# A change to a kernel

A Trainium2 kernel in raw Bass. Each change is traced through the code before it is run; then its result is given, and at the end why.

## The inputs

From the reference program:

~~~python
D_MODEL = 1024
BATCH = 1
SEQ = 512
DEPTH = 2
GRID_W = 64
CTX_LEN = 256
Q_BLOCK = 128
EPS = 1e-6
ROPE_BASE = 10000.0
H_A = 8
Q_LORA = 384
KV_LORA = 256
NOPE_A = 64
ROPE_A = 32
V_A = 64
H_B = 4
DH_B = 64
V_B = 2 * DH_B
D_FF = 2816
CONV_W = 3
QKV_B = H_B * 2 * DH_B
IN_W = Q_LORA + KV_LORA + ROPE_A + 3 * QKV_B + 2 * D_MODEL
A_HEADS = 8
HEAD_DIM = 64
A_WIDTH = A_HEADS * HEAD_DIM
IDX_HEADS = 4
IDX_DIM = 64
TOPK_MAX = 256
ATTN_SCALE = HEAD_DIM ** -0.5
IDX_SCALE = (IDX_DIM ** -0.5) * (IDX_HEADS ** -0.5)
ROPE_THETA = 500000.0
ROT_DIM = HEAD_DIM // 4
B_HEADS = 4
B_DK = 32
B_DV = 64
B_KWIDTH = B_HEADS * B_DK
B_VWIDTH = B_HEADS * B_DV
GATE_RANK = 16
GATE_TAU = 16.0
CHUNK = 64
POOL_WINDOWS = (2, 4, 8, 16)
C_GROUPS = 4
C_GROUP_DIM = 64
C_WIDTH = C_GROUPS * C_GROUP_DIM
MIX_WIDTH = A_WIDTH + B_VWIDTH + C_WIDTH
IN_WIDTH = sum(SPLIT_SIZES)
CONV_WIDTH = 3
_drawn_inputs = setup_inputs
def setup_inputs(seed=0):
    out = dict(first_inputs(seed))
    for name, value in second_inputs(seed + 1).items():
        if name != "x":
            out[name + "_2"] = value
    return out
def setup_inputs(seed=0):
    import zlib
    import numpy as np
    out = dict(_drawn_inputs(seed))
    spreads = {}
    factors = {'g_mix': 5.568,
     'g_ffn': 3.047,
     'g_q': 8.0,
     'g_kv': 8.0,
     'lam_q1': 4.593,
     'lam_k1': 4.801,
     'lam_q2': 4.577,
     'lam_k2': 5.167,
     'g_sub': 4.843,
     'conv_b': 4.653,
     'b_gate_2': 8.0,
     'gla_norm_g_2': 5.886,
     'norm2_g_2': 2.749,
     'conv_b_2': 6.677,
     'final_norm_g_2': 2.842}
    for name, (base, spread) in spreads.items():
        noise = np.random.default_rng([zlib.crc32(name.encode()), seed]).standard_normal(out[name].shape)
        drawn = base * np.exp(spread * noise) if base else spread * noise
        out[name] = __import__('jax').numpy.asarray(drawn.astype(out[name].dtype))
    for name, factor in factors.items():
        out[name] = (out[name] * factor).astype(out[name].dtype)
    return out
~~~

## The kernel

This version passes the check below. Parts that the changes do not touch are left out, as marked.

~~~python
import math
import numpy as np
import concourse.bass as bass
import concourse.mybir as mybir
from concourse.alu_op_type import AluOpType as ALU
P = 128
D = 1024
DC = D // P
CTX, SEQ = 256, 512
TOK = CTX + SEQ
LAYERS = 2
EPS = 1e-6
H_A, NOPE, ROPE_A, V_A = 8, 64, 32, 64
QK_A = NOPE + ROPE_A
Q_LORA, KV_LORA = 384, 256
H_B, DH_B = 4, 64
# ... lines 17 to 37 left out
ACC_BANKS = 4
# ... lines 39 to 62 left out
LORA_SLABS, UP_A_SLABS = 6, H_A // 2 + 1 + 1
# ... lines 64 to 69 left out
APART = CTX + 2
# ... lines 71 to 78 left out
ADA_SLOTS = (16, 3, 2, 4)
# ... lines 80 to 86 left out
class Count:
    def __init__(self, n=0):
        self.n, self.i, self.per = n, None, 0
    def add(self, k=1):
        self.n += k
        return self
    def now(self, back=0, times=1):
        v = (self.n - back) * times
        return v if self.i is None else self.i * (self.per * times) + v
# ... lines 96 to 112 left out
def groups_of(l):
    return [(0, CTX), (CTX, SEQ)] if l == 0 else [(CTX, SEQ)]
BOTH = [(0, CTX), (CTX, SEQ)]
LAT = [(CTX, SEQ)]
def roped(tiles):
    events, pending = [], None
    for name, groups, rope in tiles:
        events += [("gemm", name, g) for g in groups]
        if pending is not None:
            events.append(("rot", pending, None))
        pending = name if rope else None
    if pending is not None:
# ... lines 125 to 129 left out
def up_events(l):
    return (roped([(("q", h), groups_of(l), True) for h in range(H_A)])
            + [("gemm", ("kn", j), g) for j in range(H_A // 2) for g in BOTH])
def diff_events(l):
    return roped([(("dq", m), groups_of(l), True) for m in range(H_B)]
                 + [(("dk", m), BOTH, True) for m in range(H_B)])
# ... lines 136 to 140 left out
IN2_PLAIN = (plain("qb") + indexed(1) + plain("kb", ("rb", 0)) + indexed(2) + plain(("rb", 1), ("uc", 0), ("uc", 1))
             + indexed(3) + plain("gl"))
IN2_ROPED = roped([((name, m), LAT, True) for name in ("qa", "ka") for m in range(HEADS * HD // P)])
INDEX_ROTS, IN2_ROTS = 3, 3 + 2 * HEADS * HD // P
def items_a(l, heads):
# ... lines 146 to 152 stand in the diff
        top = [16512]
        def sb(name, shape, dt=F32, at=None):
            n = 4 * int(np.prod(shape[1:]))
            n = -(-n // 32) * 32
            if at is None:
# ... lines 158 to 184 left out
        M = 48
        qA = ph("qA", M, [P, H_A, TOK])
        cq = ph("cq", M + 24, [P, 3, TOK])
        cq_hl = ph("cq_hl", M + 33, [P, 2, 3, TOK], F32R)
        kA = ph("kA", M + 24, [P, H_A, TOK])
        vA = ph("vA", M + 51, [P, TOK // P, H_A * V_A])
# ... lines 191 to 199 left out
        dq = ph("dq", M + 24, [P, H_B, TOK])
        dk = ph("dk", M + 36, [P, H_B, TOK])
        ropeB = ph("ropeB", M + 75, [P, 2, SEQ])
        rotB = [ph(f"rotB{i}", a, [P, SEQ]) for i, a in ((0, M + 79), (1, M + 60))]
        vB = ph("vB", M + 48, [P, TOK // P, H_B * P])
        oB = ph("oB", M + 63, [P, H_B, TOK])
        pB = [ph(f"pB{i}", M + 75 + 3 * i, [P, TOK]) for i in range(4)]
        sumB = [ph(f"sumB{i}", M + 48 + 3 * i, [P, TOK]) for i in range(H_B)]
# ... lines 208 to 213 left out
        sumN = [ph(f"sumN{i}", M + 15 * i, [P, TOK]) for i in range(2)]
        sqN = [ph(f"sqN{i}", M + 3 + 3 * i, [P, TOK]) for i in range(2)]
# ... lines 216 to 269 left out
        def col(name, j=0, w=1, rows=slice(0, P)):
# ... lines 271 to 301 left out
        x_ready = sem("x_ready")
        rot_done = sem("rot_done")
        rope_in = sem("rope_in")
# ... lines 305 to 324 left out
        trig_ready = sem("trig_ready")
        idx_ready = sem("idx_ready")
        relu_ready = sem("relu_ready")
        score_step = sem("score_step")
        pool_ready = sem("pool_ready")
# ... lines 330 to 341 stand in the diff
                sp.dma_start(raw[:, s, :], wstream[bass.ds(turn * RAW_SLOTS + s, 1)].rearrange("a p n -> (a p) n"))\
                    .then_inc(raw_ready[s], 16)
            def reload(turn, s):
                sp.wait_ge(split_done, turn * (2 * RAW_SLOTS) + 2 * (s + 1 - RAW_SLOTS))
                load(turn, s)
            def load_turns(first, end):
                with sp.Fori(first, end) as i:
                    for s in range(RAW_SLOTS):
                        reload(i, s)
            def load_c(group):
                if group:
                    sp.wait_ge(ada_space, group)
                sp.dma_start(ada_c[group][:, :, :], c_in[:, 0:ADA_VECTORS[group], :]).then_inc(c_loaded, 16)
            def load_tile(group, n):
                slots, first = ADA_SLOTS[group], ada_before(group)
                if n >= slots:
                    sp.wait_ge(ada_used, first + n - slots + 1)
                sp.dma_start(ada_t[group][n % slots][:, :], ada_w[first + n]).then_inc(ada_ready[n % slots], 16)
# ... lines 360 to 362 left out
            sp.dma_start(par[:, :], params).then_inc(loaded, 16)
            sp.dma_start(x[:, :, :], x_in).then_inc(loaded, 16)
# ... lines 365 to 378 left out
            for group, first in ((2, DOWN_AT[0]), (3, DOWN_AT[1])):
                load_turns(end // RAW_SLOTS, first // RAW_SLOTS)
                ahead, tiles, n = first + RAW_SLOTS, len(ADA_GROUPS[group]), 0
                end = -(-(ahead + BOTH_DOWN) // RAW_SLOTS) * RAW_SLOTS
                for g in range(first // RAW_SLOTS * RAW_SLOTS, end):
                    reload(g // RAW_SLOTS, g % RAW_SLOTS)
                    if g == ahead:
                        load_c(group)
                    if g >= ahead:
                        for _ in range(min(-(-tiles // BOTH_DOWN), tiles - n)):
                            load_tile(group, n)
# ... lines 390 to 399 stand in the diff
            def split_slab(s, turn, first_use):
                n = turn * RAW_SLOTS + s
                hi, lo = split[:, s % SPLIT_SLOTS, 0, :], split[:, s % SPLIT_SLOTS, 1, :]
                pool.wait_ge(raw_ready[s], turn * 16 + 16)
# ... lines 404 to 415 left out
        def _(pe):
# ... lines 417 to 422 left out
            def open_acc(n):
                res.add()
                if res.n > ACC_BANKS or res.i is not None:
                    pe.wait_ge(acc_taken, res.now(back=ACC_BANKS))
                return ps[:, (res.n - 1) % ACC_BANKS, 0:n]
            def product(o, w, t, a, first, last):
                wh, wl = (w[:, j, t * P:(t + 1) * P] for j in range(2))
                nc.tensor.matmul(o, wh, a[0], start=first, stop=False)
# ... lines 431 to 440 left out
            def rotate(perm, rows, src, after):
                pe.wait_ge(acc_taken, after)
                o = open_acc(SEQ)
                nc.tensor.matmul(o[rows], col(perm, 0, P)[rows, rows], src, start=True, stop=True).then_inc(acc_ready, 1)
            def norm(segs, sums, first_bank=ACC_BANKS, heads=1):
                norms.add()
                if norms.n > 1:
                    pe.wait_ge(var_ready, norms.now(back=1))
                weight = col("ones") if heads == 1 else col("headsum", 0, P)[:, 0:P:DV]
                tiles = [[c0 + t * P for c0, n in groups for t in range(n // P)] for _, groups in segs]
# ... lines 451 to 484 left out
            def first_two(groups, act):
# ... lines 486 to 494 left out
            def project(events, weight, act, perm, rows, src, fresh=False):
                at, w = {}, None
                if fresh:
                    names = [events[0][1], next(n for _, n, _ in events if n != events[0][1])]
                    first = [[g for kind, n, g in events if kind == "gemm" and n == name] for name in names]
# ... lines 500 to 514 left out
            def mla(l):
# ... lines 516 to 568 left out
            def attn_a(l):
                nonlocal transposes
                its = items_a(l, H_A)
                wait_rot()
                def scores(i):
                    h, c, nk = its[i]
                    score_pieces(2 * (i % 2), qA[0:QK_A, h, c:c + P], lambda c0, n: kA[0:QK_A, h, c0:c0 + n], nk)
                def values(i, bank):
                    h, c, nk = its[i]
                    for t in range(nk // P):
                        mm = nc.tensor.matmul(ps[0:V_A, bank, 0:P], vA[:, t, h * V_A:(h + 1) * V_A],
                                              pT[:, t * P:(t + 1) * P], start=t == 0, stop=t == nk // P - 1)
                    return mm
                transposes = lambda i: transpose_tiles(pA[i % 2], its[i][2])
                attend(len(its), scores, values)
            def attn_b(l):
# ... lines 585 to 587 left out
                def scores(i):
                    h, c, nk = its[i]
                    for j in range(2):
                        r = slice(64 * j, 64 * j + 64)
                        if i >= 1:
                            pe.wait_ge(p_ready, maps.now() + 2 * (i - 1) + j + 1)
# ... lines 594 to 603 left out
            maps = Count()
            rots = Count()
            def wait_rot():
                pe.wait_ge(rot_done, rots.now())
            def diff(l):
                project(diff_events(l), lambda name: (0, DC, True, True, (groups_of(l) if name[0] == "dq" else BOTH)[-1]),
                        lambda name: cols(h_hl), lambda name: "perm_b", lambda name: slice(0, P),
                        lambda name: (dq if name[0] == "dq" else dk)[:, name[1], CTX:TOK])
                token_major(h_hl, [t * P for t in range(TOK // P)], 512, 4)
# ... lines 613 to 626 left out
            def mixed(l):
                G = groups_of(l)
                norm([(1, G)] * H_B, sumB, first_bank=0)
                wait_hl(4 + H_B)
# ... lines 631 to 649 left out
            def ffn(n):
                norm([(DC, [(0, n)])], sumN)
                ffn_products(n)
# ... lines 653 to 673 left out
            def ffn_both():
# ... lines 675 to 701 left out
            def in2(l):
                norm([(DC, [(0, SEQ)])], sumN)
                src = {"qa": qa, "ka": ka, "qi": qi}
# ... lines 705 to 719 left out
                nc.tensor.matmul(o, col(f"w_gate{l}", 0, P, slice(0, GATE_RANK)), gl[0:GATE_RANK, :],
                                 start=True, stop=True).then_inc(acc_ready, 1)
                projections(IN2_ROPED)
                rots.add(IN2_ROTS)
            def index_logits(t, h):
                nk = (t + 1) * P
                r = slice(64 * (h % 2), 64 * (h % 2) + 64)
                idx.add()
                pe.wait_ge(rot_done, rots.now() + INDEX_ROTS)
# ... lines 729 to 733 left out
            def gla(l):
# ... lines 735 to 740 left out
                def products(h):
                    r = slice(DK * h, DK * h + DK)
# ... lines 743 to 754 left out
                for h in range(GLA_HEADS):
# ... lines 756 to 762 left out
                    pe.wait_ge(o_taken, outs.now(back=min(h, 1)))
# ... lines 764 to 770 left out
                norm([(1, [(0, SEQ)])] * 2, sumG, heads=2)
            def dsa(l):
                nonlocal transposes
                wait_rot()
                def scores(i):
                    h, t = ITEMS_2[i]
                    r = slice(64 * (h % 2), 64 * (h % 2) + 64)
                    n = maps.now() + i
                    if i >= 4:
                        pe.wait_ge(s_max, maps.now() + i - 3)
# ... lines 781 to 790 left out
                maps.add(len(ITEMS_2))
            def mixed2(l):
                wait_hl(DC)
                with Loop(pe, 2, (slab, 4), (res, 4)):
                    for _ in range(4):
                        gemm(open_slab(), 0, DC, own(mix_hl), (0, SEQ), True)
# ... lines 797 to 833 stand in the diff
            norms, squared, rots, maps, items, outs = (Count() for _ in range(6))
            xs, merges, steps, idx = Count(4), Count(), Count(), Count()
            copy = ACT.Copy
            def take(n, closes, bank=None):
                res.add()
# ... lines 839 to 844 left out
                return ps[:, (res.n - 1) % ACC_BANKS if bank is None else bank, 0:n]
            def bring(dst, src, func=copy, **kw):
                nc.scalar.activation(dst, src, func, **kw).then_inc(acc_taken, 1)
            def step(ins):
# ... lines 849 to 858 stand in the diff
                        dst = ring[squared.n % 2]
                        if squared.n > 2:
                            act.wait_ge(sq_summed, squared.now(back=2))
                    nc.scalar.activation(dst[:, c], src(k), ACT.Square).then_inc(sq_ready, 1)
# ... lines 863 to 866 left out
            def highs(chunks, src, dst, groups, shift=None):
                for k in range(chunks):
                    full.add()
                    act.wait_ge(full_ready, full.now())
                    for g in groups:
                        c = slice(g[0], g[0] + g[1])
                        if shift is None:
                            ins = nc.scalar.activation(dst(k)[:, c], src(k)[:, c], copy)
                        else:
                            ins = nc.scalar.activation(dst(k)[:, c], src(k)[:, c], ACT.Identity, bias=shift(k, g))
                    ins.then_inc(hi_ready, 1)
            def span(groups):
                return slice(groups[0][0], groups[-1][0] + groups[-1][1])
# ... lines 880 to 885 left out
            def evacuate(events, dst, closes, rows, rotbuf, rot_rows, j=0, beside=None):
                for kind, name, g in events:
# ... lines 888 to 894 left out
                    else:
                        o = take(SEQ, False)
                        if j >= 2:
                            act.wait_ge(rot_done, rots.now() + j - 1)
                        r = rot_rows(name)
                        bring(rotbuf[j % 2][r, :], o[r, :])
                        if beside is not None:
                            beside(j)
                        j += 1
            every = lambda name: slice(0, P)
            rope_rows = slice(NOPE, QK_A)
            def mla(l):
                G = groups_of(l)
                act.wait_ge(x_ready, xs.now())
                act.dma_start(ropeA[:, :, :], rope_tab[:, 0:2, :]).then_inc(rope_in, 16)
                squares(lambda k: x[:, k, :], DC, BOTH, sumN[0], sqN)
                roots(TOK // P)
                highs(DC, lambda k: unN[k % 2], lambda k: h_hl[:, 0, k, :], BOTH, lambda k, g: mod[:, l, k, which(g)])
                def dst(name, g):
                    c = slice(g[0], g[0] + g[1])
# ... lines 915 to 918 left out
                squares(lambda k: cq[:, k, span(G)], 3, G, sumN[0], sqN)
                squares(lambda k: ckv[:, k, :], 2, BOTH, sumN[1], sqN)
# ... lines 921 to 924 left out
                for kind, name, g in up_events(l):
                    if kind == "rot":
                        o = take(SEQ, False)
                        if j >= 2:
                            act.wait_ge(rot_done, rots.now() + j - 1)
# ... lines 930 to 932 left out
                    c = slice(g[0], g[0] + g[1])
# ... lines 934 to 937 left out
                    else:
                        o = take(g[1], m == H_A // 2 - 1 and g == LAT[0])
                        nc.scalar.activation(kA[0:NOPE, 2 * m, c], o[0:NOPE, :], copy)
                        bring(kA[0:NOPE, 2 * m + 1, c], o[NOPE:P, :])
                rots.add(2 + H_A)
                act.wait_ge(rot_done, rots.now())
# ... lines 944 to 956 left out
            def attn_a(l):
                its = items_a(l, H_A)
                def exps(i):
                    nk = its[i][2]
                    act.wait_ge(s_max, maps.now() + i + 1)
                    st = stat[:, i % 2, :]
                    nc.scalar.activation(pA[i % 2][:, 0:nk], banks(2 * (i % 2), nk), ACT.Exp, bias=st[:, 0:1],
                                         scale=QK_A ** -0.5, accum_out=st[:, 2:3]).then_inc(p_ready, 1)
                attend(len(its), exps, lambda i: its[i][2], pT)
                maps.add(len(its))
            def attn_b(l):
                its = items_a(l, H_B)
                def exps(i):
                    nk = its[i][2]
                    st = stat[:, i % 2, :]
                    for j in range(2):
                        act.wait_ge(s_max, maps.now() + 2 * i + j + 1)
                        nc.scalar.activation(pB[2 * j + i % 2][:, 0:nk], banks(2 * j, nk), ACT.Exp, bias=st[:, j:j + 1],
                                             scale=DH_B ** -0.5, accum_out=st[:, 2 + j:3 + j]).then_inc(p_ready, 1)
                attend(len(its), exps, lambda i: its[i][2], pT)
                maps.add(2 * len(its))
                outs.add(len(its))
            def diff(l):
                outs.add(len(items_a(l, H_A)))
                act.wait_ge(o_taken, outs.now())
                act.dma_start(ropeB[:, :, :], rope_tab[:, 2:4, :]).then_inc(rope_in, 16)
                for k in range(4):
                    nc.scalar.activation(oA_hl[:, 0, k, span(groups_of(l))], oA[:, k, span(groups_of(l))], copy)\
                        .then_inc(hi_ready, 1)
                if l == 0:
                    silu_c(1)
                evacuate(diff_events(l), lambda name, g: (dq if name[0] == "dq" else dk)[:, name[1], g[0]:g[0] + g[1]],
                         lambda name, g: g == LAT[0], every, rotB, every)
                rots.add(2 * H_B)
                token_major(TOK // P, 512, 4, lambda t: vB[:, t, :])
# ... lines 992 to 995 left out
            def mixed(l):
# ... lines 997 to 1001 left out
                for h in range(H_B):
                    squares(lambda k: oB[:, h, c], 1, G, sumB[h], None)
                roots(H_B * (c.stop - c.start) // P)
                highs(H_B, lambda k: unB[k % 2], lambda k: oB_hl[:, 0, k, :], [(c.start, c.stop - c.start)])
# ... lines 1006 to 1018 left out
                with Loop(act, DC // per, (slab, per), (res, 4), (acc, per * (len(G) - 1)), (xs, 4)) as i:
# ... lines 1020 to 1022 left out
            def which(g):
                return slice(0, 1) if g[0] == CTX else slice(1, 2)
            def residual_term(buf, n, closes, gate):
                xs.add()
                o = take(n, closes)
                act.wait_ge(x_ready, xs.now(back=4))
                dst = buf[(xs.n - 1) % 4][:, 0:n]
                if gate is None:
# ... lines 1031 to 1033 left out
            def ffn(l, n, c0, gate, off=1):
                act.wait_ge(x_ready, xs.now())
                squares(lambda k: x[:, k, c0:c0 + n], DC, [(0, n)], sumN[0], sqN)
                roots(n // P)
                shift = None if gate is None else (lambda k, g: mod[:, l, 3 * DC + k, gate])
                highs(DC, lambda k: unN[k % 2], lambda k: h2[:, 0, k, :], [(0, n)], shift)
                with Loop(act, FC // 2, (slab, 4), (res, 4), (full, 2), (convs, 2)) as i:
                    for j in range(2):
                        full.add()
                        convs.add()
                        act.wait_ge(full_ready, full.now(back=2))
                        bring(ua[j][:, off:n + off], take(n, True))
                        bring(ub[j][:, off:n + off], take(n, True))
# ... lines 1047 to 1051 left out
                with Loop(act, 2, (slab, 12), (res, 4), (xs, 4)) as i:
                    for m in range(4):
                        slab.add(2)
                        residual_term(evd, n, True, None if gate is None else mod[:, l, bass.ds(i * 4 + (5 * DC + m), 1), gate])
            def ffn_both(l):
                act.wait_ge(x_ready, xs.now())
                squares(lambda k: x[:, k, :], DC, BOTH, sumN[0], sqN)
                roots(TOK // P)
                highs(DC, lambda k: unN[k % 2], lambda k: h2w[:, 0, k, :], BOTH, lambda k, g: mod[:, l, 3 * DC + k, which(g)])
                def tile(m, j):
                    full.add()
                    convs.add()
                    act.wait_ge(full_ready, full.now(back=2))
# ... lines 1065 to 1074 left out
                for half in range(2):
                    act.wait_ge(x_ready, xs.now())
# ... lines 1077 to 1081 left out
                    for m in range(DC):
                        for g in BOTH:
                            closes = m == DC - 1 and g == BOTH[-1]
                            if closes:
                                slab.add(BOTH_DOWN - 1)
# ... lines 1087 to 1096 stand in the diff
                    act.wait_ge(ang_ready, 2 * l + j + 1)
                    nc.scalar.activation(table[:, :], table[:, :], ACT.Sin).then_inc(trig_ready, 1)
                dsts = {"qa": qa, "ka": ka, "qi": qi, "rb": rb}
                def dst(name, g):
                    if name[0] == "uc":
# ... lines 1102 to 1107 left out
                def projections(events, j, beside=None):
                    evacuate(events, dst, lambda name, g: True,
                             lambda name: slice(0, GATE_RANK) if name == "gl" else slice(0, P), rot2, every, j, beside)
# ... lines 1111 to 1123 left out
                rots.add(IN2_ROTS)
# ... lines 1125 to 1138 left out
            def gla(l):
                for c in range(2):
                    bring(mix[:, 6 + c, :], take(SEQ, False), ACT.Identity, scale=col(f"pool_scale{l}", c))
                for h in range(GLA_HEADS):
                    heads.add()
                    act.wait_ge(att_ready, heads.now())
                    act.wait_ge(o_ready, outs.now() + max(h - 1, 0))
                    nc.scalar.activation(attT[h % 2][:, 0, P:SEQ], ps[:, 0, 0:3 * P], copy).then_inc(att_off, 1)
                    nc.scalar.activation(attT[h % 2][:, 1, 2 * P:SEQ], ps[:, 1, 0:2 * P], copy)
                    nc.scalar.activation(attT[h % 2][:, 2, 3 * P:SEQ], ps[:, 1, 2 * P:3 * P], copy).then_inc(att_off, 1)
                outs.add(GLA_HEADS)
                act.wait_ge(o_taken, outs.now())
                for k in range(2):
                    squares(lambda _: mix[:, 4 + k, :], 1, [(0, SEQ)], sumG[k], None)
                nc.scalar.activation(silu_r[:, :, :], rb[:, :, :], ACT.Silu).then_inc(silu_done, 1)
                roots(2 * 2 * QT)
            def dsa(l):
                def exps(i):
                    nk = (ITEMS_2[i][1] + 1) * P
                    act.wait_ge(s_max, maps.now() + i + 1)
                    st = stat[:, i % 2, :]
                    nc.scalar.activation(p2[i % 2][:, 0:nk], p2[i % 2][:, 0:nk], ACT.Exp, bias=st[:, 0:1],
                                         scale=HD ** -0.5, accum_out=st[:, 2:3]).then_inc(p_ready, 1)
                attend(len(ITEMS_2), exps, lambda i: (ITEMS_2[i][1] + 1) * P, pT2)
                maps.add(len(ITEMS_2))
                outs.add(len(ITEMS_2))
            def mixed2(l):
                act.wait_ge(o_taken, outs.now())
                act.wait_ge(acc_taken, res.now())
                for k in range(DC):
                    nc.scalar.activation(mix_hl[:, 0, k, :], mix[:, k, :], copy).then_inc(hi_ready, 1)
                with Loop(act, 2, (slab, 4), (res, 4), (xs, 4)):
                    for m in range(4):
                        residual_term(evo2, SEQ, True, None)
            def normed_in_place():
                act.wait_ge(x_ready, xs.now())
                squares(lambda k: x[:, k, CTX:TOK], DC, [(0, SEQ)], sumN[0], sqN)
                roots(QT)
            for l in range(LAYERS):
# ... lines 1178 to 1211 stand in the diff
            items, outs, maps, silus, merges = Count(), Count(), Count(), Count(), Count()
            idx, heads, levels, measured, tables = Count(), Count(), Count(), Count(), Count()
            rots = Count()
            def v(ins):
                vs.add()
                ins.then_inc(v_step, 1)
                dve.wait_ge(v_step, vs.now())
            def span(groups):
                return slice(groups[0][0], groups[-1][0] + groups[-1][1])
            def inverse(segs, sums, ring, heads=1):
                for j, (K, groups, _) in enumerate(segs):
                    sqs.add()
                    c = span(groups)
                    for _ in range(1, K):
# ... lines 1226 to 1228 left out
                        nc.vector.tensor_tensor(sums[j][:, c], sums[j][:, c], ring[added.n % 2][:, c], ALU.add)\
# ... lines 1230 to 1234 left out
                for _, groups, n_feat in segs:
                    tiles = sum(n for _, n in groups) // P
# ... lines 1237 to 1251 left out
            def low(src, dst, shift=None):
                dve.wait_ge(hi_ready, his.add().now())
                if shift is None:
                    ins = nc.vector.tensor_tensor(dst[1], src, dst[0].bitcast(F32), ALU.subtract)
                else:
                    for c, value in shift:
                        ins = nc.vector.scalar_tensor_tensor(dst[1][:, c], src[:, c], value, dst[0][:, c].bitcast(F32),
                                                             ALU.add, ALU.subtract)
                ins.then_inc(hl_ready, 1)
            def norm(segs, sums, ring, un, first_bank=ACC_BANKS):
                inverse([seg[0:3] for seg in segs], sums, ring)
                at, j, last = 0, 0, None
                for K, groups, _, src, gains, shift, dst in segs:
                    c = span(groups)
                    for k in range(K):
# ... lines 1267 to 1269 left out
                        for g in groups:
                            cg = slice(g[0], g[0] + g[1])
                            ins = nc.vector.scalar_tensor_tensor(u[:, cg], src(k, cg), gains(k, g),
# ... lines 1273 to 1275 left out
                        if last is not None:
                            low(*last)
                        shifts = None if shift is None else [
                            (slice(g[0] - c.start, g[0] - c.start + g[1]), shift(k, g)) for g in groups]
# ... lines 1280 to 1283 left out
            def normed_in_place(signal):
                inverse([(DC, [(0, SEQ)], D)], sumN, sqN)
                g = "g_final" if signal is x_ready else "final_g"
                for k in range(DC):
                    xk = x[:, k, CTX:TOK]
                    nc.vector.scalar_tensor_tensor(xk, xk, col(g, k), spread(ACC_BANKS, 0, SEQ), ALU.mult, ALU.mult)\
                        .then_inc(signal, 1)
            def pair(t):
                return lambda k, c: (t[:, 0, k, c], t[:, 1, k, c])
            def lat_col(g):
                return slice(0, 1) if g[0] == CTX else slice(1, 2)
            def ada_tiles(group, first, n):
                slots = ADA_SLOTS[group]
                for t in range(first, first + n):
# ... lines 1298 to 1321 left out
            def start():
# ... lines 1323 to 1327 left out
                for j in range(4):
                    nc.vector.memset(stat[:, 0, 4 + j:5 + j], 0.0).then_inc(x_ready, 1)
# ... lines 1330 to 1358 left out
            def mla(l):
# ... lines 1360 to 1372 left out
                dve.wait_ge(rot_done, rots.now() + 1 + H_A)
# ... lines 1374 to 1394 left out
            def attn_a(l):
                its = items_a(l, H_A)
                def maxima(i):
                    row_max(maps.now() + i + 1, 2 * (i % 2), its[i][2], QK_A ** -0.5, stat[:, i % 2, :])
                def normalise(i):
                    st, p = stat[:, i % 2, :], pA[i % 2][:, 0:its[i][2]]
                    dve.wait_ge(p_ready, maps.now() + i + 1)
                    v(nc.vector.reciprocal(st[:, 4:5], st[:, 2:3]))
                    nc.vector.tensor_scalar(p, p, st[:, 4:5], None, ALU.mult).then_inc(p_normed, 1)
                def output(i, bank):
                    h, c, _ = its[i]
                    r = (h % 2) * V_A
                    return nc.vector.tensor_copy(oA[r:r + V_A, h // 2, c:c + P], ps[0:V_A, bank, 0:P])
                attend(len(its), maxima, normalise, output)
                maps.add(len(its))
            def attn_b(l):
                its = items_a(l, H_B)
                def maxima(i):
                    for j in range(2):
                        row_max(maps.now() + 2 * i + j + 1, 2 * j, its[i][2], DH_B ** -0.5, stat[:, i % 2, :], j)
                def normalise(i):
                    nk, st = its[i][2], stat[:, i % 2, :]
                    p1, q1 = pB[i % 2][:, 0:nk], pB[2 + i % 2][:, 0:nk]
                    dve.wait_ge(p_ready, maps.now() + 2 * i + 2)
                    v(nc.vector.reciprocal(st[:, 4:6], st[:, 2:4]))
                    v(nc.vector.tensor_scalar(st[:, 5:6], st[:, 5:6], neg_lam[:, l:l + 1], None, ALU.mult))
                    v(nc.vector.tensor_scalar(p1, p1, st[:, 4:5], None, ALU.mult))
                    nc.vector.scalar_tensor_tensor(p1, q1, st[:, 5:6], p1, ALU.mult, ALU.add).then_inc(p_normed, 1)
                def output(i, bank):
                    h, c, _ = its[i]
                    return nc.vector.tensor_copy(oB[:, h, c:c + P], ps[:, bank, 0:P])
                attend(len(its), maxima, normalise, output)
                maps.add(2 * len(its))
            def diff(l):
                c = span(groups_of(l))
                for k in range(4):
                    low(oA[:, k, c], pair(oA_hl)(k, c))
                if l == 0:
                    free_place()
                    dve.wait_ge(c_ready, 2)
                tables.add(16)
                dve.wait_ge(rope_in, tables.now())
                some = len(ADA_GROUPS[1]) // (2 * H_B + 2)
                rope_results(diff_events(l), lambda name: (dq if name[0] == "dq" else dk)[:, name[1], CTX:TOK],
                             lambda name: slice(0, P), rotB, (ropeB[:, 0, :], ropeB[:, 1, :]),
                             beside=(lambda j: ada_tiles(1, j * some, some)) if l == 0 else None)
                if l == 0:
                    ada_tiles(1, 2 * H_B * some, len(ADA_GROUPS[1]) - 2 * H_B * some)
                    add_bias(1)
                rots.add(2 * H_B)
                res.add(TOK // P)
            def mixed(l):
# ... lines 1447 to 1472 left out
            def residual(buf, g, m):
# ... lines 1474 to 1479 left out
                nc.vector.tensor_tensor(xm, xm, buf[:, 0:g[1]], ALU.add).then_inc(x_ready, 1)
# ... lines 1481 to 1486 left out
            def ffn(l, n, c0, second):
# ... lines 1488 to 1519 left out
            def ffn_both(l):
# ... lines 1521 to 1599 left out
            def pool_windows():
# ... lines 1601 to 1603 left out
                for wbuf, width in zip(win, POOL_WINDOWS):
                    back = width // 2
# ... lines 1606 to 1613 left out
            def best_keys():
                tril, above = col("tril", 0, P), col("above", 0, P)
                v(nc.vector.tensor_copy(bias2[:, 0, 0:P], above))
                for t in range(1, QT):
# ... lines 1618 to 1632 left out
                    src = score
                    for _ in range(TOPK // 8):
                        v(nc.vector.max(top8[:, :], src[:, 0:nk]))
                        v(nc.vector.match_replace(work[:, 0:nk], top8[:, :], src[:, 0:nk], TAKEN))
                        src = work
# ... lines 1638 to 1666 left out
            def gla(l):
# ... lines 1668 to 1678 left out
                for h in range(GLA_HEADS):
# ... lines 1680 to 1688 left out
                    for j in range(QT):
                        c = slice(j * P, (j + 1) * P)
# ... lines 1691 to 1702 left out
            def dsa(l):
                def maxima(i):
                    h, t = ITEMS_2[i]
                    nk, st = (t + 1) * P, stat[:, i % 2, :]
                    dve.wait_ge(s_ready, maps.now() + i + 1)
# ... lines 1708 to 1711 left out
                def normalise(i):
                    nk, st = (ITEMS_2[i][1] + 1) * P, stat[:, i % 2, :]
                    dve.wait_ge(p_ready, maps.now() + i + 1)
# ... lines 1715 to 1722 left out
                maps.add(len(ITEMS_2))
            def mixed2(l):
                for k in range(DC):
                    low(mix[:, k, :], (mix_hl[:, 0, k, :], mix_hl[:, 1, k, :]))
                with Loop(dve, 2, (res, 4)) as i:
                    for m in range(4):
                        residual(evo2[m], (CTX, SEQ), i * 4 + m)
# ... lines 1730 to 1762 stand in the diff
    m = np.zeros((P, P), np.float32)
    for b in range(offset, P, per):
        for base in range(0, dims, 2 * q):
            for j in range(q):
                if b + base + q + j < P:
# ... lines 1768 to 1802 left out
def pack_params(a):
# ... lines 1804 to 1808 left out
    for l in range(LAYERS):
# ... lines 1810 to 1827 left out
        for g in range(4):
            r = slice(64 * (g % 2), 64 * (g % 2) + 64)
# ... lines 1830 to 1836 left out
def weight_stream(a):
# ... lines 1838 to 1845 left out
    def span(c0, n=P):
        return slice(c0, c0 + n)
# ... lines 1848 to 1851 left out
    def ffn(up, down):
        for m in range(FC):
            slab(rows(up, span(m * P)))
            slab(rows(up, span(F + m * P)))
        for m in range(DC):
            t = rows(down, span(m * P))
            for k in range(0, FC, SLAB_TILES):
                slab(t[k:k + SLAB_TILES])
# ... lines 1860 to 1868 left out
    for l in range(LAYERS):
# ... lines 1870 to 1873 left out
        for h in range(0, H_A, 2):
            slab(rows(a["w_uq"][l], span(h * QK_A, QK_A)) + rows(a["w_uq"][l], span((h + 1) * QK_A, QK_A)))
        ukv = a["w_ukv"][l].reshape(KV_LORA, H_A, NOPE + V_A)
        kn = np.ascontiguousarray(ukv[:, :, 0:NOPE]).reshape(KV_LORA, -1)
        vv = np.ascontiguousarray(ukv[:, :, NOPE:]).reshape(KV_LORA, -1)
        slab([t for j in range(H_A // 2) for t in rows(kn, span(j * P))])
        slab([vv[k * P:(k + 1) * P, span(j * P)] for k in range(2) for j in range(4)])
        c0 = Q_LORA + KV_LORA + ROPE_A
        for m in range(2 * H_B):
            slab(rows(w, span(c0 + m * P)))
        by_k(w, c0 + 2 * H_B * P, H_B * P, 4)
        c0 += 3 * H_B * P
# ... lines 1886 to 1893 left out
        else:
            ffn(a["w_up"][l], a["w_down"][l])
    for l in range(LAYERS):
# ... lines 1897 to 1910 left out
        ffn(a["w_up_2"][l], a["w_down_2"][l])
# ... lines 1912 to 1915 left out
def host_inputs(a):
    count = np.minimum(np.arange(SEQ)[None, :] + 1, np.array(POOL_WINDOWS)[:, None]).astype(np.float32)
    cnt = np.repeat(np.float32(1.0) / count, 64, axis=0).reshape(2, P, SEQ).transpose(1, 0, 2)
    return {
        "wstream": weight_stream(a),
        "ada_w": np.stack([a["w_ada"][l][:, m * P:(m + 1) * P].T for tiles in ADA_GROUPS for l, m in tiles]),
        "c_in": np.ascontiguousarray(np.broadcast_to(np.stack([a["c"][0], a["c_ctx"]]), (P, 2, D))),
        "params": pack_params(a),
        "x_in": tokens_last(np.concatenate([a["ctx"][0], a["x"][0]], 0)),
        "rope_tab": np.concatenate([axial_table(ROPE_A, P, NOPE), axial_table(DH_B, DH_B, 0)], 1),
# ... lines 1926 to 1936 stand in the diff
    nc = bacc.Bacc("TRN2", target_bir_lowering=False, num_devices=1)
    arrays = host_inputs({k: np.asarray(v) for k, v in inputs.items()})
    program(nc, arrays)
    r = run_bass_kernel_spmd(nc, [arrays], core_ids=[0])
    got = r.results[0]["out_0"]
    return np.ascontiguousarray(got.transpose(1, 0, 2).reshape(D, SEQ).T).reshape(1, SEQ, D)
~~~

## The check

Each version is built for the chip and then run in the instruction-level simulator with its race detector on. The run must end, and the outputs must be finite and agree with the reference within bounds. A version can fail by a data race, a semaphore race, a deadlock, NaN or inf, wrong values, a read of memory that it has not written, or a refusal by the build. The simulator fills memory that was never written with NaN and refuses most reads of bytes that still belong to an earlier tile. The race detector takes semaphore waits and drains, with what follows from them, as order. Queue order serves between TensorE's matmuls and transposes, except in the row-tile case below; on another engine it does not order a compute instruction's write after an earlier compute instruction's read, whatever the distance. It also counts as data races, when nothing orders them, two engines on one PSUM bank and 32-partition quadrant, reads included; two matmuls from different row tiles of one tiling mode into one bank and quadrant; and two Pool instructions in which different Q7 cores both read or both write the same 16 partitions, the cores being counted from each operand's start partition. A wait on an engine's compute instruction covers its earlier compute instructions. Most reads of SBUF or PSUM bytes last written under another tensor's name are refused, padding included.

## Change 1, to the kernel above

~~~diff
--- before.py
+++ after.py
@@ -146,7 +146,7 @@
     return [(h, CTX + P * t, TOK) for h in range(heads) for t in range(QT)] + (
         [(h, P * t, CTX) for h in range(heads) for t in range(CTX // P)] if l == 0 else [])
 ITEMS_2 = [(h, t) for t in range(QT) for h in range(HEADS)]
-def build(nc, wstream, ada_w, c_in, params, x_in, rope_tab, pos_in, cnt_in, out, stop=None):
+def build(nc, wstream, ada_w, c_in, params, x_in, rope_tab, pos_in, cnt_in, out):
     from contextlib import ExitStack
     ctx = ExitStack()
     with ctx:
@@ -330,12 +330,6 @@
         stored = sem("stored")
         final_ready = sem("final_ready")
         block = ctx.enter_context(nc.Block())
-        stages = ["ada0", "mla0", "attna0", "diff0", "attnb0", "mixed0", "ffn0",
-                  "mla1", "attna1", "diff1", "attnb1", "mixed1", "ffn1", "first",
-                  "in20", "gla20", "dsa20", "mixed20", "ffn20", "in21", "gla21", "dsa21", "mixed21", "ffn21", "final"]
-        stop_at = len(stages) if stop is None else stages.index(stop) + 1
-        def on(stage):
-            return stages.index(stage) < stop_at
         @block.sync
         def _(sp):
             def load(turn, s):
@@ -390,10 +384,9 @@
                             n += 1
                 assert n == tiles
             load_turns(end // RAW_SLOTS, N_SLABS // RAW_SLOTS)
-            if on("final"):
-                sp.wait_ge(final_ready, DC)
-                sp.dma_start(out, x[:, :, CTX:TOK]).then_inc(stored, 16)
-                sp.wait_ge(stored, 16)
+            sp.wait_ge(final_ready, DC)
+            sp.dma_start(out, x[:, :, CTX:TOK]).then_inc(stored, 16)
+            sp.wait_ge(stored, 16)
         @block.gpsimd
         def _(pool):
             zero = col("zero").to_broadcast([P, SLAB])
@@ -797,37 +790,24 @@
             for l in range(LAYERS):
                 if l == 0:
                     lambdas()
-                if on(f"mla{l}"):
-                    mla(l)
-                    rots.add(2 + H_A)
-                if on(f"attna{l}"):
-                    attn_a(l)
-                    maps.add(len(items_a(l, H_A)))
-                if on(f"diff{l}"):
-                    diff(l)
-                    rots.add(2 * H_B)
-                if on(f"attnb{l}"):
-                    attn_b(l)
-                    maps.add(2 * len(items_a(l, H_B)))
-                if on(f"mixed{l}"):
-                    mixed(l)
-                if on(f"ffn{l}"):
-                    ffn_both() if l == 0 else ffn(SEQ)
-            if on("first"):
-                norm([(DC, [(0, SEQ)])], sumN)
+                mla(l)
+                rots.add(2 + H_A)
+                attn_a(l)
+                maps.add(len(items_a(l, H_A)))
+                diff(l)
+                rots.add(2 * H_B)
+                attn_b(l)
+                maps.add(2 * len(items_a(l, H_B)))
+                mixed(l)
+                ffn_both() if l == 0 else ffn(SEQ)
+            norm([(DC, [(0, SEQ)])], sumN)
             for l in range(LAYERS):
-                if on(f"in2{l}"):
-                    in2(l)
-                if on(f"gla2{l}"):
-                    gla(l)
-                if on(f"dsa2{l}"):
-                    dsa(l)
-                if on(f"mixed2{l}"):
-                    mixed2(l)
-                if on(f"ffn2{l}"):
-                    ffn(SEQ)
-            if on("final"):
-                norm([(DC, [(0, SEQ)])], sumN)
+                in2(l)
+                gla(l)
+                dsa(l)
+                mixed2(l)
+                ffn(SEQ)
+            norm([(DC, [(0, SEQ)])], sumN)
         @block.scalar
         def _(act):
             res, acc, slab, sq, full = Count(), Count(), Count(), Count(), Count()
@@ -849,10 +829,12 @@
                 steps.add()
                 ins.then_inc(a_step, 1)
                 act.wait_ge(a_step, steps.now())
-            def squares(src, chunks, groups, first, ring):
+            def squares(src, chunks, groups, first, ring, ready=None):
                 act.wait_ge(acc_taken, res.now())
                 c = span(groups)
                 for k in range(chunks):
+                    if ready is not None:
+                        act.wait_ge(x_ready, ready(k))
                     dst = first
                     if k:
                         squared.add()
@@ -1087,10 +1069,11 @@
                             residual_term(evw, g[1], closes, mod[:, l, 5 * DC + m, which(g)])
             convs = Count()
             def in2(l):
-                act.wait_ge(x_ready, xs.now())
+                act.wait_ge(x_ready, xs.now(back=0 if l else DC))
                 act.dma_start(pos[:, :], pos_in).then_inc(rope_in, 16)
                 act.dma_start(cnt[:, :, :], cnt_in).then_inc(rope_in, 16)
-                squares(lambda k: x[:, k, CTX:TOK], DC, [(0, SEQ)], sumN[0], sqN)
+                squares(lambda k: x[:, k, CTX:TOK], DC, [(0, SEQ)], sumN[0], sqN,
+                        ready=lambda k: xs.now(back=DC - 1 - k))
                 roots(QT)
                 highs(DC, lambda k: unN[k % 2], lambda k: h2[:, 0, k, :], [(0, SEQ)])
                 for j, table in enumerate((sin2, cos2)):
@@ -1178,34 +1161,21 @@
                 if l == 0:
                     silu_c(0)
                     lambdas()
-                if on(f"mla{l}"):
-                    mla(l)
-                if on(f"attna{l}"):
-                    attn_a(l)
-                if on(f"diff{l}"):
-                    diff(l)
-                if on(f"attnb{l}"):
-                    attn_b(l)
-                if on(f"mixed{l}"):
-                    mixed(l)
-                if on(f"ffn{l}"):
-                    ffn_both(l) if l == 0 else ffn(l, SEQ, CTX, slice(0, 1))
-            if on("first"):
-                normed_in_place()
-                xs.add(DC)
+                mla(l)
+                attn_a(l)
+                diff(l)
+                attn_b(l)
+                mixed(l)
+                ffn_both(l) if l == 0 else ffn(l, SEQ, CTX, slice(0, 1))
+            normed_in_place()
+            xs.add(DC)
             for l in range(LAYERS):
-                if on(f"in2{l}"):
-                    in2(l)
-                if on(f"gla2{l}"):
-                    gla(l)
-                if on(f"dsa2{l}"):
-                    dsa(l)
-                if on(f"mixed2{l}"):
-                    mixed2(l)
-                if on(f"ffn2{l}"):
-                    ffn(l, SEQ, CTX, None, off=2)
-            if on("final"):
-                normed_in_place()
+                in2(l)
+                gla(l)
+                dsa(l)
+                mixed2(l)
+                ffn(l, SEQ, CTX, None, off=2)
+            normed_in_place()
         @block.vector
         def _(dve):
             res, vs, sqs, norms, his, added, ada = (Count() for _ in range(7))
@@ -1730,33 +1700,20 @@
             for l in range(LAYERS):
                 if l == 0:
                     start()
-                if on(f"mla{l}"):
-                    mla(l)
-                if on(f"attna{l}"):
-                    attn_a(l)
-                if on(f"diff{l}"):
-                    diff(l)
-                if on(f"attnb{l}"):
-                    attn_b(l)
-                if on(f"mixed{l}"):
-                    mixed(l)
-                if on(f"ffn{l}"):
-                    ffn_both(l) if l == 0 else ffn(l, SEQ, CTX, False)
-            if on("first"):
-                normed_in_place(x_ready)
+                mla(l)
+                attn_a(l)
+                diff(l)
+                attn_b(l)
+                mixed(l)
+                ffn_both(l) if l == 0 else ffn(l, SEQ, CTX, False)
+            normed_in_place(x_ready)
             for l in range(LAYERS):
-                if on(f"in2{l}"):
-                    in2(l)
-                if on(f"gla2{l}"):
-                    gla(l)
-                if on(f"dsa2{l}"):
-                    dsa(l)
-                if on(f"mixed2{l}"):
-                    mixed2(l)
-                if on(f"ffn2{l}"):
-                    ffn(l, SEQ, CTX, True)
-            if on("final"):
-                normed_in_place(final_ready)
+                in2(l)
+                gla(l)
+                dsa(l)
+                mixed2(l)
+                ffn(l, SEQ, CTX, True)
+            normed_in_place(final_ready)
 def columns(v):
     return np.ascontiguousarray(v).reshape(-1, P).T
 def swap_matrix(dims, q, per, offset=0):
@@ -1926,11 +1883,11 @@
         "pos_in": np.ascontiguousarray(np.broadcast_to(a["positions_2"], (P, SEQ))),
         "cnt_in": np.ascontiguousarray(cnt),
     }
-def program(nc, arrays, stop=None):
+def program(nc, arrays):
     args = [nc.dram_tensor(name, v.shape, mybir.dt.from_np(v.dtype), kind="ExternalInput").ap()
             for name, v in arrays.items()]
     out = nc.dram_tensor("out_0", (P, DC, SEQ), F32, kind="ExternalOutput").ap()
-    build(nc, *args, out, stop=stop)
+    build(nc, *args, out)
 def kernel(**inputs):
     import concourse.bacc as bacc
     from concourse.bass_utils import run_bass_kernel_spmd
~~~

### Trace

1. The hunks, in order.
- `build` loses the parameter `stop`.
- `stages`, `stop_at` and `on` are removed.
- SP queue: the store of `x[:, :, CTX:TOK]` with `final_ready` and `stored` loses its `if on("final")`.
- TensorE: the stage calls lose their guards; counters `rots`, `maps`.
- ScalarE `squares` gains `ready=None` and a wait on `x_ready` inside the `k` loop.
- ScalarE `in2`: the first `x_ready` wait becomes `xs.now(back=0 if l else DC)`, and `squares` gets `ready=lambda k: xs.now(back=DC - 1 - k)`. It touches `x_ready`, `pos`, `cnt`, `rope_in`, `x`, `sumN[0]`, `sqN`.
- ScalarE and VectorE stage calls lose their guards.
- `program` loses `stop`.

2. Does removing `on` alter the instruction streams? `kernel` calls `program(nc, arrays)`, so `stop` was `None`, `stop_at = len(stages)`, and every `on(stage)` was true. The new bodies keep the same calls in the same order, with every `rots.add`, `maps.add` and `xs.add(DC)`. No wait leaves with the guards. A use of `on` or `stop` in left-out lines cannot be checked; none remains in the printed lines. The other callers of `squares` pass five arguments, get `ready` as `None` and emit what they did.

3. Values of `x_ready`. Let X be `xs.now()` at ScalarE's `normed_in_place()` after the first stack, where `act.wait_ge(x_ready, xs.now())` waits for X. Then `xs.add(DC)` gives X+8, as DC = 1024 // 128 = 8. VectorE's `normed_in_place(x_ready)` runs `inverse(...)` and then, for k = 0..7, `scalar_tensor_tensor(xk, xk, ...).then_inc(signal, 1)`, so chunk k is rewritten at X+k+1.

4. The waits of `in2(0)`. Top wait: X+8−8 = X, already passed in step 3, so it orders nothing new. Per-chunk waits `xs.now(back=7-k)`: k=0 gives X+1, k=3 gives X+4, k=7 gives X+8. Each equals the increment of the write of chunk k. Is the read `src(k)` early? No: the wait stands before the `Square` of chunk k. The printed increments of `x_ready` (`start`, `residual`, `normed_in_place`) are all VectorE's, so each value names one instruction. All values are reached without help from `in2(0)`: the eight rewrites have no wait in their loop.

5. The waits of `in2(1)`. The top wait is unchanged, Y = `xs.now()`. The per-chunk waits are Y−7 .. Y, all at or below Y, and add nothing. That `xs.i` is cleared after `Loop` is decided in left-out lines; `now` is affine in `back` either way.

6. Square of chunk 0 writes `sumN[0]` after X+1 rather than X+8. Who used `sumN[0]` last? ScalarE wrote it in the preceding `squares`, VectorE added into it in `inverse`, and TensorE read it in `norm([(DC, [(0, SEQ)])], sumN)`. VectorE's adds are issued before the first rewrite, and a wait on an engine's compute instruction covers its earlier compute instructions, so X+1 closes them. TensorE's reads feed the statistics that ScalarE's `roots(QT)` and the tail of `inverse` consume, and the rewrite of chunk 0 reads `spread(ACC_BANKS, 0, SEQ)`, which results from them. Those waits are in left-out lines, but they all lie before VectorE's loop, which has no wait between k=0 and k=7. Any order on another engine that X+8 carried is therefore carried by X+1 as well.

7. Chunks 1..7 write `ring[squared.n % 2]`, that is `sqN`. The guard `act.wait_ge(sq_summed, squared.now(back=2))` is unchanged and orders each write after VectorE's add that last read that slot. Does `sqN` or `sumN[0]` overlap what the rewrites still in flight touch? Those read and write `x[:, k, CTX:TOK]`, read `col(g, k)` in `par`, and read PSUM through `spread`. `sumN[0]` sits at M = 48 and `sqN` at M+3 and M+6 by `ph`, while `x` and `par` live through the whole kernel. `Square` of chunk k reads `x[:, k]` while VectorE rewrites `x[:, k+1]`, disjoint bytes. No conflict arises here.

8. The DMAs into `pos` and `cnt` now issue after X only, plus whatever ScalarE waited for inside `normed_in_place()`. The Trainium skill, DMA: Bandwidth & Descriptors, says any semaphore wait happens on the issuing sequencer and the DMA engines wait on none. So the question is which accesses to those bytes are unordered. The addresses of `pos` and `cnt` are in left-out lines. What was lost is the order after VectorE's `inverse` and rewrites, and through them after TensorE's `norm` and ScalarE's own squares and roots.
- `roots(QT)` precedes the DMAs on ScalarE. It needs TensorE's sums, which need VectorE's adds, which need the squares, so its waits (not printed) must already follow the uses of `sqN` and of `sumN[0]`.
- After `roots`, VectorE handles the variances, TensorE spreads them into PSUM, and VectorE rewrites `x`. These touch norm statistics, `par`, `x` and PSUM, all used again by the norm of `in2` while `pos` and `cnt` are live, so they cannot share bytes with them.
- `pos` and `cnt` are loaded before `in2`'s own `squares`, which writes `sumN[0]` and `sqN` with no `rope_in` wait printed between, so they cannot overlap those buffers either.
- Older phase buffers of `ffn` (`h2`, `ua`, `ub`, `evd`) were consumed before the last residual add, X, which is the same kind of guard that `in2(1)` uses with Y.
The suspicion finds no access to collide with.

9. `rope_in`. Can the earlier increments disturb a wait? The previous load is `ropeB` in `diff(1)`, and VectorE's `dve.wait_ge(rope_in, tables.now())` for it precedes the residual add that gives X on the same engine. The two new increments follow X, so they remain ordered after that wait. The totals are unchanged.

10. PSUM. Can TensorE's next `norm` write bank `ACC_BANKS` = 4 onward while VectorE's rewrites still read `spread`? The Trainium skill, PSUM — Partial Sum Buffer, calls any two engines on one bank and quadrant a collision. With K = 8 the sum `sumN[0]` is complete only after VectorE's seven adds in the next `inverse`, issued after all eight rewrites, and after chunk 7's square, which waits for X+8. TensorE needs that sum before it multiplies; its wait line is left out. ScalarE's `roots(QT)` comes after the X+8 wait, as does everything later in `in2`, so the later order is as before.

11. Deadlock: every new wait value is at most the old X+8 or Y, so none can block longer.

12. Weighing. The guards were all true, and the new waits match the per-chunk increments exactly. The riskiest new accesses are the earlier `act.dma_start` into `pos` and `cnt`, held by `act.wait_ge(x_ready, ...)` at X, and the write of `sumN[0]`, closed by `act.wait_ge(x_ready, ready(k))` at X+1. The residual risk is a data race through addresses that are not printed. The version should pass.

Verdict before the run: it passes the check (chance of passing: 84 in 100).

### Result

The version passed the check.

## Why change 1 passed

A near version failed with a data race:

~~~text
RaceCondition: Single-core race (core 0)
WRITE(cnt_200) without proper synchronization with prior op READ(evd2_151) which is DVE instruction #2631, but this WRITE is only synchronized with DVE instructions through #2628. The current op is SDMA packets on HWDGE queue of Activation (qActDynamicHW) engines 0,1,2,3,4,5,6,7,8,9,10,11,12,13,14,15 (#7 on engine 0).
Prior Instruction I-20361 : DVE TensorTensor out=[dt.float32@x_51_set:R[DVE_tmp_20370][[6144, 128], [1, 512]]] in=[dt.float32@x_51_set:R[DVE_tmp_20370][[6144, 128], [1, 512]], dt.float32@evd2_151_set:[[512, 128], [1, 512]]] op=AluOpType.add  update:S[x_ready]++1
[cut]
~~~

From that version to this one (the hunks that bear on the fault; 7 others are left out):

~~~diff
--- before.py
+++ after.py
@@ -1090,5 +1070,5 @@
             convs = Count()
             def in2(l):
-                act.wait_ge(x_ready, xs.now(back=DC))
+                act.wait_ge(x_ready, xs.now(back=0 if l else DC))
                 act.dma_start(pos[:, :], pos_in).then_inc(rope_in, 16)
                 act.dma_start(cnt[:, :, :], cnt_in).then_inc(rope_in, 16)
~~~

The weak point is the pair of loads `act.dma_start(pos[:, :], pos_in)` and `act.dma_start(cnt[:, :, :], cnt_in)`. The message shows that `cnt` shares bytes with `evd2`, which VectorE's residual add into `x` reads. The rule comes from the message: the DMA write must be ordered by a wait after the last read of those bytes.

The line that keeps it right is `act.wait_ge(x_ready, xs.now(back=0 if l else DC))`.

For l = 0, `xs.add(DC)` has just counted the eight in-place rewrites of `x`, so `back=DC` gives the count of the last residual add of `ffn`. All `evd` reads are covered.

For l = 1, `ffn` precedes `in2` directly, and its last eight increments are the residual adds themselves. With Y = `xs.now()`, the near version's `back=DC` waits for Y−8, before all eight. The strongest earlier wait is `xs.now(back=4)` in the last `residual_term`, Y−4. With buf[(xs.n − 1) % 4] and Y taken as a multiple of 4 (part of the count runs through left-out lines), add Y−1 reads slot 2, three adds past Y−4; the message names #2631 against #2628, which fits this pair. The differing line changes the wait only for l = 1, so the load at fault is that of `in2(1)`. `back=0` waits for Y and covers it.

The per-chunk waits X+1 to X+8 match the rewrites of chunks 0 to 7. The simulator pass settles nothing about the chip (not run).

The trace in hindsight. Steps 4, 5 and 8 decided it: X+1 to X+8 match the chunk rewrites, `in2(1)` keeps its wait at Y, and step 8 named `evd` as consumed by the last residual add X, the very buffer that the near version's message shows under `cnt`. Step 5 did not test why l = 1 needs `back=0`.

Steps 5, 6, 8 and 10 rested on left-out lines: `Loop`, the waits of `roots` and `inverse`, the addresses of `pos` and `cnt`, and TensorE's wait in `norm`. The result settles, for the race detector, that the earlier loads and the earlier write of `sumN[0]` meet no unordered access, and that no stray `on` or `stop` is executed.

To carry over. When a phase-entry wait is loosened by a fixed `back` count, evaluate it at every call site and name the instructions that made the skipped increments. A DMA issued right after that wait into reused SBUF must still follow the last read of the previous phase's buffer.
